# A change to a kernel

A Trainium2 kernel in raw Bass. Each change is traced through the code before it is run; then its result is given, and at the end why.

## The inputs

From the reference program:

~~~python
D_MODEL = 1024
BATCH = 1
SEQ = 512
DEPTH = 2
CHUNK = 64
QBLOCK = 128
HEAD_DIM = 64
EPS = 1e-6
H_FOX = 8
H_CHK = 8
N_LEFT_CHUNKS = 8
BAND = (N_LEFT_CHUNKS + 1) * CHUNK
REL_CLIP = 256
N_REL = CHUNK - 1 + REL_CLIP + 1
FORGET_BIAS = 3.0
H_SB = 8
H_MLA = 8
Q_LORA = 384
KV_LORA = 256
NOPE_DIM = 64
ROPE_DIM = 32
V_DIM = 64
ROPE_THETA = 10000.0
D_FF = 4 * D_MODEL
N_EVEN = (DEPTH + 1) // 2
N_ODD = DEPTH // 2
W_FOX = H_FOX * HEAD_DIM
W_CHK = H_CHK * HEAD_DIM
W_SB = H_SB * HEAD_DIM
W_MLA = H_MLA * V_DIM
SPLIT_AB = [W_FOX, W_FOX, W_FOX, H_FOX, W_CHK, W_CHK, W_CHK]
SPLIT_CD = [W_SB, W_SB, W_SB, Q_LORA, KV_LORA, ROPE_DIM]
IN_AB = sum(SPLIT_AB)
IN_CD = sum(SPLIT_CD)
MIX_AB = W_FOX + W_CHK
MIX_CD = W_SB + W_MLA
DEPTH_2 = 1
NORM_EPS = 1e-6
NEG_INF = -1e30
FORCE_SCORE = 1e9
DIFF_HEADS = 4
DIFF_VDIM = 2 * HEAD_DIM
DIFF_Q_BLOCK = 128
NSA_HEADS = 8
NSA_KV_GROUPS = 2
NSA_HPG = NSA_HEADS // NSA_KV_GROUPS
CMP_LEN = 32
CMP_STRIDE = 16
SEL_LEN = 64
WINDOW = 512
def setup_inputs(seed=0):
    out = dict(first_inputs(seed))
    for name, value in second_inputs(seed + 1).items():
        if name != "x":
            out[name + "_2"] = value
    return out
def setup_inputs(seed=0):
    import zlib
    import numpy as np
    out = dict(_drawn_inputs(seed))
    spreads = {}
    factors = {'rel_bias': 2.786,
     'q_norm': 8.0,
     'kv_norm': 5.384,
     'attn_norm_g_2': 4.949,
     'diff_subln_g_2': 7.46,
     'cmp_pe_k_2': 8.0,
     'cmp_pe_v_2': 3.51,
     'ffn_norm_g_2': 4.114,
     'final_norm_g_2': 2.808}
    for name, (base, spread) in spreads.items():
        noise = np.random.default_rng([zlib.crc32(name.encode()), seed]).standard_normal(out[name].shape)
        drawn = base * np.exp(spread * noise) if base else spread * noise
        out[name] = jnp.asarray(drawn.astype(out[name].dtype))
    for name, factor in factors.items():
        out[name] = (out[name] * factor).astype(out[name].dtype)
    return out
~~~

## The kernel

This version passes the check below. Parts that the changes do not touch are left out, as marked.

~~~python
from contextlib import ExitStack, contextmanager
import numpy as np
import concourse.bass as bass
from concourse import mybir
F32 = mybir.dt.float32
F32R = mybir.dt.float32r
I32 = mybir.dt.int32
ALU = mybir.AluOpType
ACT = mybir.ActivationFunctionType
X = mybir.AxisListType.X
P = 128
S = 512
# ... lines 13 to 15 left out
SLAB = 8 * P
HEAD = 64
# ... lines 18 to 30 left out
CQ = 2 * 32
# ... lines 32 to 42 left out
def columns(spec):
    at, out = 0, {}
    for name, width in spec:
        out[name] = slice(at, at + width)
# ... lines 47 to 98 left out
AB_AHEAD, AB_STEPS, HALF, TURN_AT = 30, 32, 3, 5
TABLES = {8: 0, 11: 1, 19: 2, 23: 3}
def units(items, low, high):
    at = 0
    for name, p, n in items:
        for j in range(n):
            if low <= at < high:
# ... lines 106 to 109 left out
def half(s, side):
    low = AB_AHEAD + (2 * s + side) * HALF
    return low, low + HALF
# ... lines 113 to 124 left out
def out_tile(n, kt):
    cuts = (0,) + OUT_CUTS[n] + (KT,)
    part = max(k for k in range(len(cuts)) if cuts[k] <= kt)
    name = "rest" if part == len(cuts) - 2 else "part%d" % part
    return name, n, kt - cuts[part], cuts[part + 1] - cuts[part]
# ... lines 130 to 132 left out
def is_late(name, p):
    return name[:4] in ("part", "rest") or (p >= 4 and name != "vt")
# ... lines 135 to 157 left out
E_GROUPS = [(6, (("q", 0), ("k", 0), ("v", 0), ("kc", 0))), (6, (("vc", 0), ("q", 1), ("k", 1), ("v", 1))),
            (8, (("mix", 0, (("q", 2), ("k", 2), ("v", 2))),)),
            (10, (("q", 3), ("mix", 1, (("k", 3), ("v", 3), ("ks", 0))))),
            (8, (("nq", 0), ("ng", 0), ("kw", 0), ("vs", 0), ("vw", 0))),
            (64, (("nq", 1), ("b", 0), ("b", 1), ("nq", 2), ("b", 2), ("b", 3), ("nq", 3),
# ... lines 163 to 167 left out
ROTATED = ("q", "k", "kc", "ks", "kw", "nq")
# ... lines 169 to 200 left out
E_ROPE = {}
for h in sorted(E_PLAN):
    for name, p, turn in ends_of(h):
        if name in ROTATED:
            E_ROPE[name, p] = len(E_ROPE) + 1
# ... lines 206 to 212 left out
FINAL = [(0, 1), (1, 2), (2, 4), (4, 6), (6, 7), (7, 8)]
def y_rows(y_out, n):
    low, high = FINAL[n]
    return y_out[low * P:high * P, :].rearrange("(j p) s -> p j s", p=P)
def build(nc, slabs, x_in, params_in, consts_in, pos1_in, pos2_in, rel_in, lam_in, y_out):
    n_slabs = slabs.shape[0]
    rel_rows = nc.dram_tensor("rel_rows", (8, E_LEN), F32, kind="Internal").ap()
    with ExitStack() as stack:
        def sb(name, shape, dt=F32, scope=stack):
            return scope.enter_context(nc.sbuf_tensor(name, [P] + list(shape), dt))
        def sem(name):
            return stack.enter_context(nc.semaphore(name))
        G = stack.enter_context(nc.psum_tensor("gemm_banks", [P, 3, S], F32))
        SC = stack.enter_context(nc.psum_tensor("score_banks", [P, 4, S], F32))
        OB = stack.enter_context(nc.psum_tensor("out_bank", [P, S], F32))
        x = sb("x", [KT, S])
        h_hi, h_lo = sb("h_hi", [KT, S], F32R), sb("h_lo", [KT, S], F32R)
# ... lines 230 to 236 stand in the diff
        q_t, k_t = sb("q_t", [2, S], F32, region), sb("k_t", [2, S], F32, region)
        region.close()
# ... lines 239 to 244 stand in the diff
        V, VT = sb("V", [2, NB, P]), sb("VT", [S])
        probs, turned = sb("probs", [2, 2, S]), sb("turned", [2, S])
        tmp = sb("tmp", [4, S])
        small = sb("small", [32])
        top, mass, share = sb("top", [2, 2]), sb("mass", [2, 2]), sb("share", [2, 2])
        wf = sb("wf", [KT, 40], F32R)
        tops, cmp_w, sub_g = sb("tops", [NB, 2]), sb("cmp_w", [NB, 2]), sb("sub_g", [1])
        neg_lam = sb("neg_lam", [1])
        rstd, rstd_in = sb("rstd", [S]), sb("rstd_in", [S])
        gain2 = sb("gain2", [KT])
        region = ExitStack()
        fox = sb("fox", [S], F32R, region)
        fox_of = sb("fox_of", [4, P], F32R, region)
        table, causal_ab = sb("table", [2, 2, S], F32, region), sb("causal_ab", [S], F32, region)
        lam_parts = sb("lam_parts", [S], F32, region)
        region.close()
        region = ExitStack()
        cn_hi, cn_lo = sb("cn_hi", [C_TILES, S], F32R, region), sb("cn_lo", [C_TILES, S], F32R, region)
        kr = sb("kr", [S], F32, region)
        inner = ExitStack()
        c_raw = sb("c_raw", [C_TILES, S], F32, inner)
# ... lines 266 to 272 stand in the diff
        gates = sb("gates", [NB, 24], F32, region)
        sc_c, pc = sb("sc_c", [NB, CQ], F32, region), sb("pc", [NB, CQ], F32, region)
        blk = sb("blk", [CMP_M, CC], F32, region)
        blk_hi, blk_lo = sb("blk_hi", [CMP_M, CC], F32R, region), sb("blk_lo", [CMP_M, CC], F32R, region)
        left = ExitStack()
        x2 = sb("x2", [2, S], F32, left)
        left.close()
        left = ExitStack()
        hs, hx, hidT = sb("hs", [256], F32, left), sb("hx", [2, CC], F32, left), sb("hidT", [2, CC], F32, left)
        left.close()
        region.close()
        region = ExitStack()
        m_first = sb("m_first", [KT, S], F32, region)
        g_b = sb("g_b", [KT, S], F32, region)
        del m_first
        region.close()
        region = ExitStack()
        m_hi, m_lo = sb("m_hi", [KT, S], F32R, region), sb("m_lo", [KT, S], F32R, region)
        region.close()
        hold = stack.enter_context(nc.sbuf_tensor("region_m", [P, 2 * KT * S + 4], F32))
        del hold
        region = ExitStack()
        sq, acc, acc2 = sb("sq", [2, S], F32, region), sb("acc", [S], F32, region), sb("acc2", [S], F32, region)
        region.close()
        region = ExitStack()
        soft = sb("soft", [2, 2, S], F32, region)
        region.close()
        region = ExitStack()
        sq_e, rs = sb("sq_e", [S], F32, region), sb("rs", [S], F32, region)
        pcT = sb("pcT", [2, S], F32, region)
        region.close()
        hold = stack.enter_context(nc.sbuf_tensor("region_n", [P, 4 * S], F32))
        del hold
# ... lines 306 to 318 left out
        swapped, rope_ready = sem("swapped"), sem("rope_ready")
# ... lines 320 to 334 left out
        scored, maxed, weighed = sem("scored"), sem("maxed"), sem("weighed")
# ... lines 336 to 338 left out
        block = stack.enter_context(nc.Block())
        marks = {}
        @block.sync
        def _(sp):
# ... lines 343 to 349 left out
            for cosine, pos_in in ((cos1, pos1_in), (cos2, pos2_in)):
# ... lines 351 to 358 left out
            for n in range(0, len(FINAL), 2):
                sp.wait_ge(y_ready, n + 1)
                sp.dma_start(y_rows(y_out, n), x[:, slice(*FINAL[n]), :]).then_inc(y_stored, 16)
            sp.wait_ge(y_stored, 16 * len(FINAL))
        @block.gpsimd
        def _(pool):
            with pool.Fori(0, n_slabs // 2) as i:
                for j in range(2):
                    for k in range(2):
                        part = slice(k * (SLAB // 2), (k + 1) * (SLAB // 2))
                        pool.wait_ge(slab_hi, i * 4 + (2 * j + k + 1))
                        pool.tensor_tensor(w_lo[:, j, part], raw[:, j, part], w_hi[:, j, part].bitcast(F32),
                                           ALU.subtract).then_inc(slab_split, 1)
            if n_slabs % 2:
                for k in range(2):
                    part = slice(k * (SLAB // 2), (k + 1) * (SLAB // 2))
                    pool.wait_ge(slab_hi, 2 * n_slabs + k - 1)
                    pool.tensor_tensor(w_lo[:, 0, part], raw[:, 0, part], w_hi[:, 0, part].bitcast(F32),
                                       ALU.subtract).then_inc(slab_split, 1)
        @block.tensor
        def _(pe):
# ... lines 380 to 384 left out
            def product(out, kt, width, rhs_hi, rhs_lo, first, last, col=None):
                col = kt * P if col is None else col
                w = slice(col, col + width)
                high, low = w_hi[:, c.slab.slot, w], w_lo[:, c.slab.slot, w]
                pe.matmul(out, high, rhs_hi, start=first, stop=False)
                pe.matmul(out, high, rhs_lo, start=False, stop=False)
                return pe.matmul(out, low, rhs_hi, start=False, stop=last)
# ... lines 392 to 405 left out
            def norm_sum(squares, sums=None, bank=1):
                c.acc.now += squares
                pe.wait_ge(acc_ready, c.acc.at())
                pe.matmul(OB[:, :] if bank else SC[:, 3, :], ones, (acc if sums is None else sums)[:, :], start=True,
                          stop=True).then_inc(norm_full, 1)
            pe.wait_ge(zeros_ready, 1)
            for n in range(5):
                pe.matmul(SC[:, 0, :], turned[:, 0, 0:P], turned[:, 0, :], start=True, stop=True)
# ... lines 414 to 423 left out
            for kt in range(KT):
                pe.matmul(OB[0:40, :], wf[:, kt, :], h_hi[:, kt, :], start=kt == 0, stop=False, skip_group_check=True)
                last = pe.matmul(OB[0:8, :], wf[:, kt, 0:8], h_lo[:, kt, :], start=False, stop=kt == KT - 1,
                                 skip_group_check=True)
# ... lines 428 to 447 left out
            def products(low, high):
                for name, p, j, n in units(AB_ITEMS, low, high):
# ... lines 450 to 466 left out
            def scores(s):
# ... lines 468 to 475 left out
                if p < 4:
                    for head in range(2):
                        rows = slice(HEAD * head, HEAD * (head + 1))
                        pe.matmul(SC[:, 2 * b + head, 0:w], fox_of[rows, p, :], fox[rows, 0:w],
                                  start=True, stop=False, skip_group_check=True)
                for head in range(2):
                    rows = slice(HEAD * head, HEAD * (head + 1))
                    pe.matmul(SC[:, 2 * b + head, 0:w], q_t[rows, p % 2, i * P:w], k_t[rows, p % 2, 0:w],
                              start=(p >= 4), stop=True, skip_group_check=True).then_inc(scored, 1)
# ... lines 485 to 492 left out
            def values(s):
# ... lines 494 to 499 left out
                for j in range(i + 1):
                    for head in range(2):
                        chans = slice(HEAD * head, HEAD * (head + 1))
                        last = pe.matmul(OB[chans, i * P:w], V[:, p % 2, j, chans],
                                         turned[:, head, j * P:(j + 1) * P], start=(j == 0), stop=(j == i),
                                         skip_group_check=True)
                        if j == i:
                            last.then_inc(valued, 1)
            def early_out(n, low, high):
# ... lines 509 to 511 left out
                for kt in range(low, high):
# ... lines 513 to 520 left out
                    last = pe.matmul(bank, low_w, u_hi[:, kt, :], start=False, stop=kt == KT - 1,
                                     skip_group_check=True)
# ... lines 523 to 591 left out
            def cd_products(tiles):
                for name, p, j, n in tiles:
# ... lines 594 to 599 left out
                    else:
                        bank = open_ring(at) if j == 0 else G[:, at, :]
                        if name[:4] in ("part", "rest"):
# ... lines 603 to 618 left out
            def cd_bias(s):
# ... lines 620 to 622 left out
                for head in range(2):
                    pe.matmul(SC[:, 2 * b + head, i * P:w], ident_r[:, :], strict_r[:, :], start=True, stop=False,
                              skip_group_check=True)
            def cd_scores(s):
                p, i, b, w = block_of(s)
                if p >= 4:
# ... lines 629 to 632 left out
                    for head in range(2):
                        q, k = ((QT, KTT), (QM, KM))[head]
                        pe.matmul(SC[:, 2 * b + head, 0:w], q[0:96, p % 2, i * P:w], k[0:96, p % 2, 0:w], start=True,
                                  stop=True, skip_group_check=True).then_inc(scored, 1)
# ... lines 637 to 639 left out
                for head in range(2):
                    rows = slice(HEAD * head, HEAD * (head + 1))
                    pe.matmul(SC[:, 2 * b + head, 0:w], q_t[rows, p % 2, i * P:w], k_t[rows, p % 2, 0:w], start=False,
                              stop=True, skip_group_check=True).then_inc(scored, 1)
            def cd_flip(s):
                p, i, b, w = block_of(s)
                pe.wait_ge(evened, cd_evened(s))
                for head in range(2):
                    for j in range(i + 1):
                        last = pe.transpose(SC[:, 2 * b + head, j * P:(j + 1) * P],
                                            probs[:, b, head, j * P:(j + 1) * P], ident)
                last.then_inc(flipped, 1)
            def cd_values(s):
# ... lines 653 to 658 left out
                for j in range(i + 1):
                    for head in range(2):
                        chans = slice(HEAD * head, HEAD * (head + 1))
                        last = pe.matmul(OB[chans, i * P:w], V[:, p % 2, j, chans],
                                         turned[:, head, j * P:(j + 1) * P], start=(j == 0), stop=(j == i),
                                         skip_group_check=True)
# ... lines 665 to 693 left out
            def e_tile(name, p, j, n):
# ... lines 695 to 700 left out
                if name == "w1":
                    if j == 0:
                        pe.wait_ge(blk_lo_ready, p + 1)
                    cols = slice(unit % 8 * P, unit % 8 * P + 256)
                    high, low = w_hi[:, c.slab.slot, cols], w_lo[:, c.slab.slot, cols]
                    pe.matmul(bank[0:CC, 0:256], blk_hi[:, j, :], high, start=(j == 0), stop=False)
                    pe.matmul(bank[0:CC, 0:256], blk_lo[:, j, :], high, start=False, stop=False)
                    last = pe.matmul(bank[0:CC, 0:256], blk_hi[:, j, :], low, start=False, stop=(j == n - 1))
# ... lines 709 to 725 left out
            def e_turn(name, p):
# ... lines 727 to 739 left out
                elif name == "w2":
                    pe.wait_ge(hid_ready, p + 1)
                    w2 = PC[("w2_k", "w2_v")[p]].start
                    for t in range(2):
                        cols = params[:, w2 + HEAD * t:w2 + HEAD * (t + 1)]
                        if p == 0:
                            last = pe.matmul(bank[0:HEAD, 0:CC], cols, hidT[:, t, :], start=(t == 0), stop=(t == 1))
                    for g in range(2 * p):
                        for t in range(2):
                            cols = params[:, w2 + HEAD * t:w2 + HEAD * (t + 1)]
                            last = pe.matmul(bank[0:CMP_BLOCKS, HEAD * g:HEAD * (g + 1)],
                                             hidT[:, t, CMP_BLOCKS * g:CMP_BLOCKS * (g + 1)], cols,
                                             start=(t == 0), stop=(t == 1))
                elif name == "ns":
                    pe.wait_ge(sub_sq, p + 1)
                    last = pe.matmul(bank, ones, sq_e[:, :], start=True, stop=True)
                elif name == "cs":
# ... lines 757 to 764 stand in the diff
                        last = pe.transpose(bank[0:CQ, i * P:(i + 1) * P], pc[:, i, :], ident)
                close_ring(last, at, name, p)
            def e_half(h):
                for name, p, j, n in E_PLAN.get(h, ()):
                    if n == 1:
                        e_turn(name, p)
                    else:
                        e_tile(name, p, j, n)
            def e_scores(s):
                p, i, br, w = e_step(s)
# ... lines 775 to 790 stand in the diff
                pe.wait_ge(evened, 112 + (s + 1 if s < DIFF_STEPS else 2 * (s + 1) - DIFF_STEPS))
                for head in range(1 if br == 0 else 2):
                    for j in range(i + 1):
                        last = pe.transpose(SC[:, 2 * b + head, j * P:(j + 1) * P],
                                            probs[:, b, head, j * P:(j + 1) * P], ident)
                last.then_inc(flipped, 1)
            def e_compressed(s):
                p, i, br, w = e_step(s)
                if br == 1:
                    if i == 0:
                        pe.wait_ge(gemm_free, max(done["pct", p], done["w2", 1]))
# ... lines 802 to 806 left out
                    pe.matmul(OB[:, i * P:w], V_cmp[:, :], pcT[:, p % 2, i * P:w], start=True, stop=False,
                              skip_group_check=True)
            def e_values(s):
                p, i, br, w = e_step(s)
                pe.wait_ge(taken, E_BASE + s + 1)
                if br == 0:
# ... lines 813 to 817 left out
                    for j in range(i + 1):
                        last = pe.matmul(OB[:, i * P:w], V[:, p % 2, j, :], turned[:, 0, j * P:(j + 1) * P],
                                         start=(j == 0), stop=(j == i), skip_group_check=True)
                    last.then_inc(valued, 1)
                    return
                if p == 0 and i == 0:
                    pe.wait_ge(gemm_free, done[("vst", "vwt")[br - 1], 0])
                for j in range(i + 1):
                    for head in range(2):
                        chans = slice(HEAD * head, HEAD * (head + 1))
                        last = pe.matmul(OB[chans, i * P:w], (V_sel, V_win)[br - 1][:, j, chans],
                                         turned[:, head, j * P:(j + 1) * P], start=False, stop=(br == 2 and j == i),
                                         skip_group_check=True)
# ... lines 831 to 879 left out
        def _(act):
            c = Counts()
            def split(off=2):
# ... lines 883 to 887 left out
                for k in range(2):
                    part = slice(k * (SLAB // 2), (k + 1) * (SLAB // 2))
                    act.activation(w_hi[:, m % 2, part], raw[:, m % 2, part], ACT.Copy).then_inc(slab_hi, 1)
# ... lines 891 to 894 left out
            def link(ins):
                ins.then_inc(act_step, 1)
                c.link.now += 1
                act.wait_ge(act_step, c.link.at())
# ... lines 899 to 934 left out
            def residual(j, gains, more=None):
# ... lines 936 to 938 left out
                if more is not None:
# ... lines 940 to 954 left out
            def products(low, high):
                for name, p, j, n in units(AB_ITEMS, low, high):
# ... lines 957 to 961 left out
            def weigh(s, w):
# ... lines 963 to 966 left out
                for head in range(2):
                    act.activation(probs[:, b, head, 0:w], SC[:, 2 * b + head, 0:w], ACT.Exp,
                                   bias=top[:, b, head:head + 1], scale=-1.0,
                                   accum_out=mass[:, b, head:head + 1]).then_inc(weighed, 1)
            def even(s, w, need):
                b = s % 2
                act.wait_ge(shared, need)
# ... lines 974 to 1097 left out
            def soften(s):
                if s < STICK_STEPS:
                    b, w = s % 2, (s % 4 + 1) * P
                    z, part = SC[:, 2 * b:2 * b + 2, 0:w], soft[:, b, :, 0:w]
                    act.wait_ge(scored, 2 * (AB_STEPS + s + 1))
# ... lines 1103 to 1110 left out
                if s < STICK_STEPS:
                    act.activation(c_raw[:, 0:2, 0:w], z, ACT.Relu)
                    act.activation(part, part, ACT.Ln, bias=ones[:, 0:1]).then_inc(softened, 1)
# ... lines 1114 to 1152 left out
            def windows(src, kv):
                for g in range(2):
                    rows = slice(64 * g, 64 * g + 64)
                    act.activation(x2[0:64, g, :], src[rows, :], ACT.Copy).then_inc(x2_ready, 1)
                    act.activation(x2[64:128, g, 0:S - 1], src[rows, 1:S], ACT.Copy).then_inc(x2_ready, 1)
# ... lines 1158 to 1160 left out
            def e_late(name, p):
                if name == "kc":
                    act.wait_ge(rope_ready, E_ROPE["kc", 0])
# ... lines 1164 to 1186 left out
            def e_swaps(h):
                for name, p, turn in ends_of(h):
                    if name in ROTATED:
                        n = E_ROPE[name, p]
                        act.wait_ge(gemm_free, taken_out[name, p])
                        if n > 2:
                            act.wait_ge(rope_ready, n - 2)
# ... lines 1194 to 1301 left out
            for n in range(len(FINAL)):
                if n % 2:
                    act.wait_ge(y_ready, n + 1)
                    act.dma_start(y_rows(y_out, n), x[:, slice(*FINAL[n]), :]).then_inc(y_stored, 16)
            act.wait_ge(y_stored, 16 * len(FINAL))
        @block.vector
        def _(dve):
            c = Counts()
            def link(ins):
                ins.then_inc(dve_step, 1)
                c.link.now += 1
                dve.wait_ge(dve_step, c.link.at())
# ... lines 1314 to 1318 left out
            def move(dst, rows=slice(0, P), cols=slice(0, S)):
                dve.tensor_copy(dst, result(rows, cols)).then_inc(gemm_free, 1)
# ... lines 1321 to 1331 left out
            def add_square(first, sums=None):
# ... lines 1333 to 1336 left out
                else:
                    dve.wait_ge(acc_ready, c.acc.at())
                    dve.tensor_tensor(sums[:, :], sums[:, :], sq[:, c.acc.slot, :], ALU.add).then_inc(acc_ready, 1)
                c.acc.now += 1
            def gained(j, gains):
                dve.wait_ge(act_hi, c.hi.at(1))
                c.hi.now += 1
                dve.scalar_tensor_tensor(h_lo[:, j, :], x[:, j, :], gains[:, j:j + 1], h_hi[:, j, :].bitcast(F32),
                                         ALU.mult, ALU.subtract).then_inc(act_lo, 1)
# ... lines 1346 to 1348 left out
            def normed(src, gain, dst, factor):
                dve.scalar_tensor_tensor(dst, src, gain, factor[:, :], ALU.mult, ALU.mult).then_inc(h32_ready, 1)
                c.h32.now += 1
                dve.wait_ge(h32_ready, c.h32.at())
            def norm_tiles(src, gains, hi, lo, tiles):
                g = PC[gains].start
                normed(src[:, 0, :], params[:, g:g + 1], tmp[:, 0, :], rstd_in)
                for j in range(tiles):
# ... lines 1357 to 1359 left out
                    dve.tensor_tensor(lo[:, j, :], tmp[:, j % 2, :], hi[:, j, :].bitcast(F32),
                                      ALU.subtract).then_inc(act_lo, 1)
# ... lines 1362 to 1364 left out
            def mean(width, tile, bank=1):
                dve.wait_ge(norm_full, c.norm.at(1))
                c.norm.now += 1
                dve.tensor_scalar(tile[:, :], OB[:, :] if bank else SC[:, 3, :], 1.0 / width, EPS, ALU.mult,
                                  ALU.add).then_inc(mean_ready, 1)
                dve.wait_ge(rstd_ready, c.rstd.at(1))
                c.rstd.now += 1
            def add_out(gains=None, beside=lambda j: None, more=False, squares=True, last_apart=False, banks=None):
# ... lines 1373 to 1377 left out
                for j in range(KT):
# ... lines 1379 to 1381 left out
                    dve.tensor_tensor(x[:, j, :], bank, x[:, j, :], ALU.add).then_inc(gemm_free, 1)
# ... lines 1383 to 1426 left out
            dve.tensor_tensor(wf[:, :, 32:40], forget, wf[:, :, 0:8].bitcast(F32), ALU.subtract).then_inc(forget_split, 1)
# ... lines 1428 to 1431 left out
            for j in range(1, KT):
# ... lines 1433 to 1435 left out
                dve.tensor_tensor(acc[:, :], (acc if j > 1 else g_b[:, 0, :])[:, :], g_b[:, j, :],
                                  ALU.add).then_inc(acc_ready, 2 if j == 1 else 1)
# ... lines 1438 to 1469 left out
            def maxima(s, w, masks):
                b = s % 2
                dve.wait_ge(scored, 2 * (s + 1))
# ... lines 1473 to 1484 left out
            def take(s):
# ... lines 1486 to 1489 left out
                dve.tensor_copy(turned[:, :, 0:w], SC[:, 2 * b:2 * b + 2, 0:w]).then_inc(taken, 1)
# ... lines 1491 to 1494 left out
            def mixed(p):
                dve.wait_ge(act_hi, c.hi.at(p + 1))
                dve.tensor_tensor(u_lo[:, p, :], OB[:, :], u_hi[:, p, :].bitcast(F32),
                                  ALU.subtract).then_inc(act_lo, 1)
            def bias_table(s):
                if s - 2 in TABLES:
                    n = TABLES[s - 2]
                    dve.wait_ge(t_landed, 16 * (n + 1))
                    dve.tensor_tensor(table[:, n % 2, :, 0:P], table[:, n % 2, :, 0:P],
                                      consts[:, CO["chunk"]][:, ::-1].unsqueeze(1).to_broadcast([P, 2, P]),
                                      ALU.add).then_inc(t_ready, 1)
# ... lines 1506 to 1509 left out
            dve.tensor_tensor_scan(tmp[0:8, 2, :], tmp[0:8, 1, :], tmp[0:8, 3, :], 0.0, ALU.add, ALU.add).then_inc(fox_ready, 1)
# ... lines 1511 to 1513 left out
            dve.tensor_tensor(fox[32:40, :], tmp[0:8, 2, :], fox[0:8, :].bitcast(F32), ALU.subtract).then_inc(fox_ready, 1)
            evacuated(2 * KT, 3 * KT)
            def tables_begun():
# ... lines 1517 to 1520 left out
                dve.tensor_reduce(small[:, 0:2], prods, X, ALU.add).then_inc(lam_in_ready, 1)
                dve.wait_ge(rel_landed, 16)
                rows = table[0:8, 1, :, :].rearrange("p a b -> p (a b)")
                dve.tensor_copy(rows[:, 0:65], rel[:, 0:1].to_broadcast([8, 65])).then_inc(rel_ready, 1)
                dve.tensor_copy(rows[:, 65:385], rel).then_inc(rel_ready, 1)
                dve.tensor_copy(rows[:, 385:E_LEN], rel[:, N_REL - 1:N_REL].to_broadcast([8, E_LEN - 385])).then_inc(rel_ready, 1)
            rel = turned[0:8, 1, 0:N_REL]
            evacuated(3 * KT, AB_AHEAD)
            for s in range(AB_STEPS + 1):
# ... lines 1530 to 1542 left out
                if s == 2:
                    dve.wait_ge(lam_exp, 1)
                    dve.scalar_tensor_tensor(neg_lam[:, :], small[:, 3:4], -LAM_INIT, small[:, 2:3], ALU.add, ALU.subtract)
# ... lines 1546 to 1559 left out
            def split_u(j, s):
                dve.wait_ge(act_hi, c.hi.at(1))
                dve.tensor_tensor(u_lo[:, j, :], tmp[:, 2 + s, :], u_hi[:, j, :].bitcast(F32),
                                  ALU.subtract).then_inc(act_lo, 1)
# ... lines 1564 to 1592 left out
            dve.tensor_tensor(tmp[0:32, 2, :], bank[0:32, :], cos1[0:32, :], ALU.mult)
            link(dve.tensor_tensor(tmp[0:32, 3, :], bank[32:64, :], sin1[32:64, :], ALU.mult))
            dve.tensor_tensor(kr[0:32, :], tmp[0:32, 2, :], tmp[0:32, 3, :], ALU.add).then_inc(gemm_free, 1)
# ... lines 1596 to 1600 left out
            def cd_evacuated(tiles):
                for name, p, j, n in tiles:
# ... lines 1603 to 1607 left out
                    if name[:4] == "part":
                        last = dve.tensor_tensor(x[:, p, :], bank, x[:, p, :], ALU.add)
# ... lines 1610 to 1612 left out
                    if p >= 4 and name != "vt":
                        dve.wait_ge(scored, 64 + 8 * (p - 1))
# ... lines 1615 to 1624 left out
                    elif name[0] == "c":
                        head = int(name[1])
                        dve.tensor_copy((KTT, KM)[head][0:64, p % 2, :], bank[0:64, :])
                        last = dve.tensor_copy(VT[64 * head:64 * head + 64, :], bank[64:128, :])
                    else:
                        dst = (QT, QM)[int(name[1])][:, p % 2, :]
                        dve.scalar_tensor_tensor(tmp[64:96, 3, :], bank[96:128, :], MLA_SCALE, sin1[96:128, :], ALU.mult,
                                                 ALU.mult)
                        dve.scalar_tensor_tensor(dst[0:96, :], bank[0:96, :], MLA_SCALE, cos1[0:96, :], ALU.mult,
                                                 ALU.mult).then_inc(gemm_free, 1)
                        dve.wait_ge(gemm_free, c.gemm.at())
                        dve.tensor_tensor(dst[64:96, :], dst[64:96, :], tmp[64:96, 3, :], ALU.add).then_inc(q_ready, 1)
# ... lines 1637 to 1639 left out
            def stick(s):
                b, w = s % 2, (s % 4 + 1) * P
                z = SC[:, 2 * b:2 * b + 2, 0:w]
                dve.wait_ge(softened, s + 1)
                for head in range(2):
                    back = soft[:, b, head, 0:w][:, ::-1]
                    last = dve.tensor_tensor_scan(back, back, c_raw[:, head, 0:w][:, ::-1], 0.0, ALU.add, ALU.add)
                link(last)
                dve.tensor_tensor(probs[:, b, :, 0:w], z, soft[:, b, :, 0:w], ALU.subtract).then_inc(maxed, 1)
            def cd_take(s):
# ... lines 1650 to 1653 left out
                dve.tensor_copy(turned[:, :, 0:w], SC[:, 2 * b:2 * b + 2, 0:w]).then_inc(taken, 1)
# ... lines 1655 to 1658 left out
            def cd_mixed(p):
                dve.wait_ge(act_hi, c.hi.at(p + 1))
                dve.tensor_tensor(u_lo[:, p, :], OB[:, :], u_hi[:, p, :].bitcast(F32),
                                  ALU.subtract).then_inc(act_lo, 1)
            def shared_keys(par):
                dve.wait_ge(scored, 64 + 2 * (12 + 4 * par))
                dve.tensor_copy(KTT[64:96, par, :], kr[0:32, :])
# ... lines 1666 to 1673 left out
            link(dve.memset(cos1[0:64, :], 1.0))
# ... lines 1675 to 1700 left out
            def second_block(j):
                if j == 1:
                    wide_mask(sin1, "causal")
                if j == 3:
                    dve.memset(kcmp[:, :], 0.0)
# ... lines 1706 to 1709 left out
            dve.tensor_tensor(rstd[:, :], SC[:, 3, :], tmp[:, 2, :], ALU.mult).then_inc(mean_ready, 1)
# ... lines 1711 to 1714 left out
            for table2 in (cos2, sin2):
# ... lines 1716 to 1720 left out
            def e_blocks(kv):
                dve.wait_ge(x2_ready, 4 * (kv + 1))
                dve.tensor_tensor(
                    blk[:, :, :].rearrange("p m (g c) -> p m g c", g=2), window,
                    params[:, PC[("pe_k", "pe_v")[kv]]].unsqueeze(2).unsqueeze(3).to_broadcast([P, CMP_M, 2, CMP_BLOCKS]),
                    ALU.add).then_inc(blk_ready, 1)
            def e_blocks_low(kv):
                dve.wait_ge(blk_hi_ready, kv + 1)
                dve.tensor_tensor(blk_lo[:, :, :], blk[:, :, :], blk_hi[:, :, :].bitcast(F32),
                                  ALU.subtract).then_inc(blk_lo_ready, 1)
            def e_third(name, p):
                if name == "kc":
                    e_blocks(0)
                elif name == "ns":
                    dve.wait_ge(act_hi, c.hi.at(p + 1))
                    dve.tensor_tensor(u_lo[:, p, :], sq_e[:, :], u_hi[:, p, :].bitcast(F32),
                                      ALU.subtract).then_inc(act_lo, 1)
# ... lines 1738 to 1749 stand in the diff
                    link(dve.reciprocal(hidT[:, :, :], hidT[:, :, :]))
                    dve.tensor_tensor(hidT[:, :, :], hidT[:, :, :], hx[:, :, :], ALU.mult).then_inc(hid_ready, 1)
                elif name == "gt":
                    dve.wait_ge(gate_exp, 1)
                    link(dve.tensor_scalar(gates[:, :, :], gates[:, :, :], 1.0, None, ALU.add))
                    link(dve.reciprocal(gates[:, :, :], gates[:, :, :]))
                elif name == "cs":
                    p4 = pc[:, :, :].rearrange("p i (h c) -> p i h c", h=2)
                    keep = consts[:, CO["cmp_keep"]].rearrange("p (i c) -> p i c", i=NB)
                    dve.wait_ge(pc_exp, p + 1)
                    link(dve.tensor_reduce(tops[:, :, :], p4, X, ALU.add))
# ... lines 1761 to 1770 left out
            def e_first(name, p, turn):
# ... lines 1772 to 1778 left out
                if name in ROTATED and E_ROPE[name, p] > 2:
                    dve.wait_ge(swapped, E_ROPE[name, p] - 2)
                dve.wait_ge(gemm_full, c.gemm.at(1))
                c.gemm.now += 1
                if name in ROTATED:
                    scale = QK_SCALE if name in ("q", "nq") else 1.0
                    dve.scalar_tensor_tensor(tmp[:, E_ROPE[name, p] % 2, :], bank, -scale, sin2[:, :], ALU.mult, ALU.mult)
                    last = dve.scalar_tensor_tensor(rotated(name, p), bank, scale, cos2[:, :], ALU.mult, ALU.mult)
# ... lines 1787 to 1801 left out
                elif name == "w2" and p == 0:
                    dve.tensor_copy(kcmp[0:64, 0:CMP_BLOCKS], bank[0:64, 0:CMP_BLOCKS])
                    last = dve.tensor_copy(kcmp[64:128, 32:32 + CMP_BLOCKS], bank[0:64, CMP_BLOCKS:CC])
                elif name == "w2":
                    dve.tensor_copy(V_cmp[0:CMP_BLOCKS, 0:HEAD], bank[0:CMP_BLOCKS, 0:HEAD])
                    last = dve.tensor_copy(V_cmp[32:32 + CMP_BLOCKS, HEAD:P], bank[0:CMP_BLOCKS, HEAD:P])
                elif name == "ns":
                    last = dve.tensor_scalar(rs[:, :], bank, 1.0 / P, EPS, ALU.mult, ALU.add)
                elif name == "cs":
                    neg = consts[:, CO["cmp_neg"]].rearrange("p (i c) -> p i c", i=NB)
                    last = dve.tensor_tensor(sc_c[:, :, :].rearrange("p i (h c) -> p i h c", h=2),
                                             bank[:, 0:NB * CQ].rearrange("p (i h c) -> p i h c", i=NB, h=2),
                                             neg.unsqueeze(2).to_broadcast([P, NB, 2, 32]), ALU.add)
                elif name == "pct":
                    last = dve.tensor_copy(pcT[0:CQ, p % 2, :], bank[0:CQ, :])
                last.then_inc(gemm_free, 1)
                dve.wait_ge(gemm_free, c.gemm.at())
                if name == "cs":
                    s4 = sc_c[:, :, :].rearrange("p i (h c) -> p i h c", h=2)
                    link(dve.tensor_reduce(tops[:, :, :], s4, X, ALU.max))
                    dve.tensor_tensor(s4, s4, tops[:, :, :].unsqueeze(3).to_broadcast([P, NB, 2, 32]),
                                      ALU.subtract).then_inc(logits_ready, 1)
            def e_half(h):
                for name, p, turn in ends_of(h - 3):
                    if name == "kc":
# ... lines 1827 to 1839 left out
            def e_take(s):
                p, i, br, w = e_step(s)
# ... lines 1842 to 1845 left out
                if br == 0:
                    last = dve.tensor_copy(turned[:, 0, 0:w], SC[:, 2 * b, 0:w])
                else:
                    last = dve.tensor_copy(turned[:, :, 0:w], SC[:, 2 * b:2 * b + 2, 0:w])
                last.then_inc(taken, 1)
            def e_shares(s):
                p, i, br, w = e_step(s)
# ... lines 1853 to 1855 left out
                if br == 0:
                    last = dve.tensor_scalar(share[:, b, 1:2], share[:, b, 1:2], neg_lam[:, :], None, ALU.mult)
                else:
                    at = 8 * br + p
                    last = dve.tensor_tensor(share[:, b, :], share[:, b, :], gates[:, i, at:at + 5:4], ALU.mult)
                last.then_inc(shared, 1)
            def e_combine(s):
                b, w = s % 2, e_step(s)[3]
                dve.wait_ge(halved, s + 1)
                dve.scalar_tensor_tensor(probs[:, b, 0, 0:w], probs[:, b, 0, 0:w], share[:, b, 0:1], probs[:, b, 1, 0:w],
                                         ALU.mult, ALU.add).then_inc(evened, 1)
            def e_mixed(p):
                dve.wait_ge(act_hi, c.hi.at(4 + p + 1))
                dve.tensor_tensor(u_lo[:, 4 + p, :], OB[:, :], u_hi[:, 4 + p, :].bitcast(F32),
                                  ALU.subtract).then_inc(act_lo, 1)
# ... lines 1871 to 1877 left out
            for s in range(E_STEPS + 1):
                if s < E_STEPS:
                    maxima(E_BASE + s, e_step(s)[3], [sin1[:, S - e_step(s)[3]:S]] * 2)
# ... lines 1881 to 1896 left out
            for n in range(KT):
# ... lines 1898 to 1906 left out
                link(dve.tensor_tensor(tmp[:, 2, :], tmp[:, 2, :], tmp[:, 3, :], ALU.add))
                link(dve.tensor_scalar(m_hi[:, n, :], tmp[:, 2, :], 1.0, None, ALU.mult))
                dve.tensor_tensor(m_lo[:, n, :], tmp[:, 2, :], m_hi[:, n, :].bitcast(F32),
                                  ALU.subtract).then_inc(act_lo, 1)
# ... lines 1911 to 1933 left out
            for low, high in FINAL:
                dve.tensor_tensor(x[:, low:high, :], g_b[:, low:high, :],
                                  rstd[:, :].unsqueeze(1).to_broadcast([P, high - low, S]), ALU.mult).then_inc(y_ready, 1)
# ... lines 1937 to 1944 left out
def pack_slabs(a):
    def column_tiles(w, n=None):
        return [slab(w[:, j:j + P]) for j in range(0, w.shape[1], P)]
    def heads(w, at):
        return [slab(w[:, at + 512 * part + P * p:at + 512 * part + P * (p + 1)])
# ... lines 1950 to 2074 left out
~~~

## The check

Each version is built for the chip and then run in the instruction-level simulator with its race detector on. The run must end, and the outputs must be finite and agree with the reference within bounds. A version can fail by a data race, a semaphore race, a deadlock, NaN or inf, wrong values, a read of memory that it has not written, or a refusal by the build. The simulator fills memory that was never written with NaN and refuses most reads of bytes that still belong to an earlier tile.

## Change 1, to the kernel above

~~~diff
--- before.py
+++ after.py
@@ -230,7 +230,15 @@
         u_hi, u_lo = sb("u_hi", [KT, S], F32R), sb("u_lo", [KT, S], F32R)
         raw = sb("raw", [2, SLAB])
         w_hi, w_lo = sb("w_hi", [2, SLAB], F32R), sb("w_lo", [2, SLAB], F32R)
-        cos1, sin1, cos2, sin2 = (sb(n, [S]) for n in ("cos1", "sin1", "cos2", "sin2"))
+        region = ExitStack()
+        cos1, sin1 = sb("cos1", [S], F32, region), sb("sin1", [S], F32, region)
+        region.close()
+        region = ExitStack()
+        k_sel_hi, k_win_hi = sb("k_sel_hi", [S], F32R, region), sb("k_win_hi", [S], F32R, region)
+        region.close()
+        hold = stack.enter_context(nc.sbuf_tensor("region_cos", [P, 2 * S], F32))
+        del hold
+        cos2, sin2 = sb("cos2", [S]), sb("sin2", [S])
         consts, params = sb("consts", [N_CONST]), sb("params", [N_PARAM])
         ident_r, strict_r = sb("ident_r", [P], F32R), sb("strict_r", [P], F32R)
         region = ExitStack()
@@ -239,6 +247,10 @@
         region = ExitStack()
         QT, KTT = sb("QT", [2, S], F32, region), sb("KT", [2, S], F32, region)
         QM, KM = sb("QM", [2, S], F32, region), sb("KM", [2, S], F32, region)
+        region.close()
+        region = ExitStack()
+        QT_lo, KT_lo = sb("QT_lo", [2, S], F32R, region), sb("KT_lo", [2, S], F32R, region)
+        QT_hi, KT_hi = sb("QT_hi", [2, S], F32R, region), sb("KT_hi", [2, S], F32R, region)
         region.close()
         hold = stack.enter_context(nc.sbuf_tensor("region_qk", [P, 8 * S], F32))
         del hold
@@ -266,7 +278,10 @@
         inner.close()
         region.close()
         region = ExitStack()
-        k_sel, k_win = sb("k_sel", [S], F32, region), sb("k_win", [S], F32, region)
+        left = ExitStack()
+        k_sel, k_win = sb("k_sel", [S], F32, left), sb("k_win", [S], F32, left)
+        left.close()
+        k_sel_lo, k_win_lo = sb("k_sel_lo", [S], F32R, region), sb("k_win_lo", [S], F32R, region)
         V_sel, V_win = sb("V_sel", [NB, P], F32, region), sb("V_win", [NB, P], F32, region)
         kcmp, V_cmp = sb("kcmp", [CQ], F32, region), sb("V_cmp", [P], F32, region)
         o_raw = sb("o_raw", [S], F32, region)
@@ -757,8 +772,10 @@
                     pe.wait_ge(rope_ready, E_ROPE["nq", p])
                     pe.wait_ge(gemm_free, done["w2", 0])
                     for i in range(NB):
-                        last = pe.matmul(bank[:, i * CQ:(i + 1) * CQ], QT[:, p % 2, i * P:(i + 1) * P], kcmp[:, :],
-                                         start=True, stop=True)
+                        pe.matmul(bank[:, i * CQ:(i + 1) * CQ], QT_hi[:, p % 2, i * P:(i + 1) * P].bitcast(F32),
+                                  kcmp[:, :], start=True, stop=False)
+                        last = pe.matmul(bank[:, i * CQ:(i + 1) * CQ], QT_lo[:, p % 2, i * P:(i + 1) * P].bitcast(F32),
+                                         kcmp[:, :], start=False, stop=True)
                 elif name == "pct":
                     pe.wait_ge(pc_ready, p + 1)
                     for i in range(NB):
@@ -775,16 +792,21 @@
                 if s >= 2:
                     pe.wait_ge(taken, E_BASE + s - 1)
                 if br == 0:
-                    keys, need = KTT[:, p % 2, :], max(E_ROPE["q", p], E_ROPE["k", p])
+                    keys, need = (KT_hi[:, p % 2, :], KT_lo[:, p % 2, :]), max(E_ROPE["q", p], E_ROPE["k", p])
                 else:
-                    keys = (k_sel, k_win)[br - 1][:, :]
+                    keys = ((k_sel_hi[:, :], k_sel_lo[:, :]), (k_win_hi[:, :], k_win_lo[:, :]))[br - 1]
                     need = max(E_ROPE["nq", p], E_ROPE[("ks", "kw")[br - 1], 0])
                 if i == 0:
                     pe.wait_ge(rope_ready, need)
-                for head in range(2):
-                    rows = slice(HEAD * head, HEAD * (head + 1))
-                    pe.matmul(SC[:, 2 * (s % 2) + head, 0:w], QT[rows, p % 2, i * P:w], keys[rows, 0:w], start=True,
-                              stop=True, skip_group_check=True).then_inc(scored, 1)
+                n = max(w, 2 * P)
+                for queries, part in ((QT_hi, 0), (QT_hi, 1), (QT_lo, 0)):
+                    for head in range(2):
+                        rows = slice(HEAD * head, HEAD * (head + 1))
+                        last = pe.matmul(SC[:, 2 * (s % 2) + head, 0:n], queries[rows, p % 2, i * P:w],
+                                         keys[part][rows, 0:n], start=(queries is QT_hi and part == 0),
+                                         stop=queries is QT_lo, skip_group_check=True)
+                        if queries is QT_lo:
+                            last.then_inc(scored, 1)
             def e_flip(s):
                 p, i, br, w = e_step(s)
                 b = s % 2
@@ -1738,12 +1760,23 @@
             def rotated(name, p):
                 return {"q": QT[:, p % 2, :], "nq": QT[:, p % 2, :], "k": KTT[:, p % 2, :], "ks": k_sel[:, :],
                         "kw": k_win[:, :], "kc": sq_e[:, :]}[name]
+            def parts_of(name, p):
+                return {"q": (QT_hi[:, p % 2, :], QT_lo[:, p % 2, :]), "nq": (QT_hi[:, p % 2, :], QT_lo[:, p % 2, :]),
+                        "k": (KT_hi[:, p % 2, :], KT_lo[:, p % 2, :]), "ks": (k_sel_hi[:, :], k_sel_lo[:, :]),
+                        "kw": (k_win_hi[:, :], k_win_lo[:, :])}[name]
             def e_second(name, p):
                 if name in ROTATED:
                     n = E_ROPE[name, p]
                     dve.wait_ge(swapped, n)
                     dst = rotated(name, p)
-                    dve.tensor_tensor(dst, dst, tmp[:, 2 + n % 2, :], ALU.add).then_inc(rope_ready, 1)
+                    added = dve.tensor_tensor(dst, dst, tmp[:, 2 + n % 2, :], ALU.add)
+                    if name == "kc":
+                        added.then_inc(rope_ready, 1)
+                    else:
+                        high, low = parts_of(name, p)
+                        link(added)
+                        link(dve.tensor_copy(high, dst))
+                        dve.tensor_tensor(low, dst, high.bitcast(F32), ALU.subtract).then_inc(rope_ready, 1)
                 elif name == "tk":
                     dve.wait_ge(hid_exp, p + 1)
                     link(dve.tensor_scalar(hidT[:, :, :], hidT[:, :, :], 1.0, None, ALU.add))
~~~

### Trace

1. The diff, hunk by hunk.
 - Hunk 1: `cos1, sin1` go in a closed region. `k_sel_hi, k_win_hi` (F32R, [S] each) go in a second closed region. `region_cos` holds 2*S floats.
 - Hunk 2: `QT_lo, KT_lo, QT_hi, KT_hi` overlay region_qk.
 - Hunk 3: `k_sel, k_win` go in a nested scope, with `k_sel_lo, k_win_lo` after it.
 - Hunk 4: the "cs" matmul becomes two matmuls, on `QT_hi` and `QT_lo` bitcast to F32, into the ring bank.
 - Hunk 5: `e_scores` becomes three F32R products over `n = max(w, 2 * P)` columns of the SC banks; `scored` rises on the third.
 - Hunk 6: `parts_of` is new. `e_second` links the rope add, copies high, subtracts low, then raises `rope_ready`.

2. Addresses from hunks 1 to 3. With S = 512, a [S] tile is 2048 bytes per partition.
 - In region_cos, `cos1` is bytes 0 to 2047 and `sin1` is 2048 to 4095. After `region.close()` the second scope starts at the same base, so `k_sel_hi` is 0 to 2047 and `k_win_hi` is 2048 to 4095.
 - In region_qk, QT is 0 to 4095, KT 4096 to 8191, QM 8192 to 12287 and KM 12288 to 16383. QT_lo equals QT, KT_lo equals KT, QT_hi equals QM and KT_hi equals KM.
 - `k_sel_lo` equals `k_sel`, and `k_win_lo` equals `k_win`.
 - No total grows: the hold of 2*S replaces two [S] tiles, and the other two overlays have the size of what they cover.

3. Is the in-place low part sound? `dve.tensor_tensor(low, dst, high.bitcast(F32), ALU.subtract)` reads and writes the same addresses element by element. Source and destination start together, so no element is read after its own overwrite. The copy to `high` follows `link(added)`, and the subtract follows the copy's `link`. The Trainium skill on VectorE says a same-engine read after write needs a semaphore, and both have one. Closed.

4. Can `QT_hi` overwrite QM while the tensor engine still reads it? QM and KM are last read by `cd_scores` for p >= 4. The first E product ("q", 0) comes later on the tensor queue and consumes the second block's x times its gains, which depends on the CD output. Its rope result is waited for through `gemm_full`, and matmuls complete in program order per the skill page. Closed.

5. Reuse of the parity slot. At q, p = 2 the write to `QT_hi[:, 0, :]` needs the p = 0 scores finished. It comes after `e_first` wrote `QT[:, 0, :]`, which stands behind the wait on `scored` in `maxima`. `scored` now rises on the QT_lo product, the last of each bank's three, so a count that protected QT earlier covers all three reads. For head 0 the increment comes before head 1's last matmul, but each step still gives exactly two. No new gap is printed.

6. Legality and width in `e_scores`.
 - For i = 0, w = 128 and n = 256: SC columns 0:256 and keys 0:256. For i = 1, n = 256. For i = 3, n = 512, exactly one 2 KiB bank.
 - Keys are complete [S] rows once `rope_ready` is met, so the extra columns hold written data.
 - Readers use 0:w. The extra 128 columns lie in the bank that the step already owns after `taken`, so no new owner appears.
 - Both operands are F32R written as F32R by the vector engine.
 - Each head has its own bank, 2b + head, so the start of one does not clear the other's bits. The sequence is start on (QT_hi, 0), then two accumulating products, stop on QT_lo. The omitted low-by-low term is tiny.

7. Hunk 4: for i = 0..3, the QT_hi product has start=True, stop=False and the QT_lo product start=False, stop=True, over columns 64i to 64i+63. Starting i = 1 clears the bank's bits but not the data, and group 0 is already finished. The values add up to QT exactly as hi + lo. The waits on `rope_ready` and `gemm_free` remain. Closed.

8. Who else uses the bytes of `cos1` and `sin1` during E? The rope of E uses `cos2` and `sin2`. The printed `cos1` uses end with CD and the memset at line 1666. But `second_block(j)` runs `wide_mask(sin1, "causal")` at j == 1, and the E loop has `maxima(E_BASE + s, e_step(s)[3], [sin1[:, S - e_step(s)[3]:S]] * 2)`. So `sin1` is the causal mask for every one of the E steps, and the diff leaves both lines as they are.

9. When does `k_win_hi` land? ("kw", 0) stands in the fifth printed entry of E_GROUPS, long before the window branch, and `e_scores` with br = 2 waits for `E_ROPE["kw", 0]`. In `e_second("kw", 0)`, `dve.tensor_copy(high, dst)` writes all 128 partitions and 512 columns of `k_win_hi`, which is all of `sin1`. No later printed line rebuilds the mask.

10. Follow one window step with i = 0 and w = 128. Scores are computed after `k_win_hi` is written. `maxima` then takes `sin1[:, 384:512]`, which now holds rotated window keys at positions 384 to 511 rather than the triangular mask. For row 0, keys 1 to 127 should be masked off; they receive a small finite key value instead. `weigh` exponentiates columns 0:w, so future keys get weight. For i = 3, w = 512, the whole key tile is applied, and the older columns, which should get no mask, are disturbed too. The same befalls selected-branch steps and any difference step issued after kw.

11. Would this show as a race instead? The copy into `k_win_hi` and the mask reads in `maxima` are both on the vector engine; the copy is followed by `link`, so later reads are ordered, and the wait of `link(added)` ahead of the copy orders the earlier reads before the write. The tensor engine only reads `k_win_hi`, after `rope_ready`. The bytes are written and finite, so neither NaN nor an unwritten read follows. The internals of `maxima` are left out, but its mask argument is plainly this tile.

12. Forecast: the splitting, the banks and the semaphore counts hold. The `k_win_hi` overlay destroys the live causal mask on every schedule, before the window branch can start. The attention then sees future keys, and the output should be finite but wrong.

Verdict before the run: it gives wrong values (chance of passing: 4 in 100).

### Result

The version read memory that it had not written, or went out of bounds.

~~~text
RuntimeError: Attempt to read data for sbuf tensor sin1 (id: 15) accessed memory that's potentially conflicting with
  - k_win_hi (line 222, 
~~~

## Trying a fix

Steps 8 to 10 found this fault. The message names `sin1` as the tensor read and `k_win_hi` as the conflicting tile, and is cut after "line 222". `k_win_hi` needs bytes free for the whole window branch; `region_m` has them behind `x2`.

~~~diff
--- before.py
+++ after.py
@@ -235,5 +235,5 @@
         region.close()
         region = ExitStack()
-        k_sel_hi, k_win_hi = sb("k_sel_hi", [S], F32R, region), sb("k_win_hi", [S], F32R, region)
+        k_sel_hi = sb("k_sel_hi", [S], F32R, region)
         region.close()
         hold = stack.enter_context(nc.sbuf_tensor("region_cos", [P, 2 * S], F32))
@@ -292,4 +292,5 @@
         left = ExitStack()
         x2 = sb("x2", [2, S], F32, left)
+        k_win_hi = sb("k_win_hi", [S], F32R, left)
         left.close()
         left = ExitStack()
~~~

`sin1` keeps its mask, since only `k_sel_hi` now lies in `region_cos`, over `cos1`. With CMP_M likely 16 and CC likely 62, `x2` ends at float 7360 and `k_win_hi` at 7872, inside the 8196 of `region_m`, so no total grows and no other tile moves. The tiles `c_raw`, `g_b` and `m_lo` share those bytes, likely in other phases. Left-out uses of them, or of `cos1`, are the remaining risk. Chance of passing: 82 in 100.

The patched version read memory that it had not written, or went out of bounds.

~~~text
RuntimeError: Attempt to read data for sbuf tensor k_win_hi (id: 77) accessed memory that's potentially conflicting with
  - g_b (line 222, 
~~~

### A second try, on top of the first

The first try cured its fault: `sin1` is no longer named. Its new place was bad. The message names `k_win_hi` as the tensor read and `g_b` as the conflicting tile, and is cut after "line 222". `g_b` follows `m_first` at floats 4096 to 8191 of `region_m`, and `k_win_hi` lay at likely 7360 to 7871, across tiles 6 and 7 of `g_b`. `E_GROUPS` prints ("kw", 0) before ("b", 0), so `g_b` is likely filled by the "b" products after the keys are written and before a window step reads them. `k_win_hi` must therefore lie below float 4096. The long-lived tiles up to `pc` end at likely 3360, so putting it directly after `pc` gives 3360 to 3871. It needs its own bytes there, since nothing printed shows `blk` finished when the window keys are split.

~~~diff
--- before.py
+++ after.py
@@ -288,9 +288,9 @@
         gates = sb("gates", [NB, 24], F32, region)
         sc_c, pc = sb("sc_c", [NB, CQ], F32, region), sb("pc", [NB, CQ], F32, region)
+        k_win_hi = sb("k_win_hi", [S], F32R, region)
         blk = sb("blk", [CMP_M, CC], F32, region)
         blk_hi, blk_lo = sb("blk_hi", [CMP_M, CC], F32R, region), sb("blk_lo", [CMP_M, CC], F32R, region)
         left = ExitStack()
         x2 = sb("x2", [2, S], F32, left)
-        k_win_hi = sb("k_win_hi", [S], F32R, left)
         left.close()
         left = ExitStack()
~~~

`k_win_hi` now ends below `g_b`, and `m_hi` is written only after the E steps. The new risk is that `blk`, `blk_hi`, `blk_lo`, `x2` and the hidden tiles move up by 512 floats. The largest end is likely 7872 of 8196, so the total holds. `g_b` appears to fill in ascending order, so the last users of moved tiles meet later `g_b` tiles than before. Left-out schedules and uses of `cos1` remain uncertain. Chance of passing: 84 in 100.

The patched version passed the check.

The run passes with `sin1` left alone for the mask and `k_win_hi` after `pc`. That cures the fault with no order added and gives up only the overlay on `sin1`. It does not prove the float numbers, the filling order of `g_b` or the end of `blk`, all guessed from left-out lines; the version was not run on a chip. "must therefore lie below float 4096" is too strong: bytes outside `region_m` would serve too, and of `g_b` only the tiles written before the last window step reads the keys are barred.

## Why change 1 failed

The deciding rule is the checker's, stated with the check: most reads are refused where the bytes last went to another tile, even if they are written and finite. Before the change, `sin1` had a slot of its own and `k_win` was a separate tile.

The first try broke the same rule in a new place. Free room at the end of one scope of `region_m` is not room free for the whole time, since a sibling scope lies over the same floats. A tile that outlives the writing of `g_b` cannot share its bytes.

A chip has no names to check. On the version with change 1 it would use rotated keys as the causal mask, so by the code the scores would be wrong (not run).

The trace in hindsight. Steps 8 to 10 reached the real cause. Step 11 turned it into the wrong outcome: "The bytes are written and finite, so neither NaN nor an unwritten read follows." It assumed that a read is refused only where nothing was ever written. The check's own text also names "most reads of bytes that still belong to an earlier tile", and that rule stops the run before any output can be compared. Step 12 repeats the error.

Step 7 says the two products add up to QT "exactly". The low part is itself stored as `F32R`, so its exactness was not shown; the patched version keeps this split and passes, so it is within the bounds. The slice of `sin1` in step 10 follows from the printed call of `maxima`, but how it changes single rows and columns rests on left-out lines; only the loss of the mask follows. Step 8 places the memset of `cos1` at line 1666; by the markers around it, lines 1666 to 1673 are left out and the memset is line 1674, which does not affect the argument.

The first try counted free floats in its own scope of `region_m` and left the other tenants to "likely in other phases". The printed `E_GROUPS` and the scope with `g_b` were the places to look first.

To carry over. When two tensor names are laid over the same bytes, list every later read under the old name, masks rebuilt in a reused table included. If one follows a write under the new name, and the bytes it reads were not written again under the old name in between, forecast this simulator's refusal, which meets most such reads, rather than wrong values. Before moving a tile into a shared region, do the same for every scope that lies over its new bytes.
